# Transformer block with differential attention, gated recurrent mixing and product-key experts

A Trainium2 kernel in Tile, and a series of changes to it. Each change is traced through the code, then its result is given.

The kernel normalises 512 tokens, projects them, and runs a causal attention branch of eight heads and a gated recurrent branch of four heads, which it merges before a product-key expert layer. Every large matmul is three fp16 matmuls on operands that `split` cuts into a high and a low part. `Ordered` chains all TensorE instructions in the order of the code, and `Filler` slips projection groups, one generator at a time, between the steps of the attention and recurrent loops. Weights pass through tiles of pool `wts`, many large activations share the four slots of tag `big`, and PSUM tiles come from tags `mm`, `s`, `tr` and `o`. In the expert layer `u_pair` computes dense activations for pieces 0 to 79 into the DRAM tile `actd`, and `u_round` computes the rest.

## The inputs

The reference program's inputs, by name, type and shape:

~~~text
x: float32 [1, 512, 1024]
c: float32 [1, 1024]
w_ada: float32 [1, 1024, 6144]
b_ada: float32 [1, 6144]
w_in: float32 [1, 1024, 8200]
b_if: float32 [1, 2, 4]
conv_w: float32 [1, 4, 1024]
conv_b: float32 [1, 1024]
da_lambda: float32 [1, 4, 64]
da_subln_g: float32 [1, 128]
ml_norm_g: float32 [1, 1024]
w_br_attn: float32 [1, 1024, 1024]
w_br_mlstm: float32 [1, 1024, 1024]
w_out: float32 [1, 1024, 1024]
ln1_g: float32 [1, 1024]
ln1_b: float32 [1, 1024]
peer_wq: float32 [1, 1024, 1024]
peer_keys: float32 [1, 2, 128, 64]
peer_u: float32 [1, 16384, 1024]
peer_v: float32 [1, 16384, 1024]
ln2_g: float32 [1, 1024]
ln2_b: float32 [1, 1024]
~~~

## The kernel

This version passes the check below. Parts that the changes do not touch are left out, as marked.

~~~python
import numpy as np
import concourse.bacc as _bacc
import concourse.bass as bass
import concourse.tile as _tile
from concourse import mybir
from concourse.bass_utils import run_bass_kernel_spmd as _run
F32 = mybir.dt.float32
F16 = mybir.dt.float16
BF16 = mybir.dt.bfloat16
U32 = mybir.dt.uint32
AF = mybir.ActivationFunctionType
ALU = mybir.AluOpType
AX = mybir.AxisListType
PSUM = bass.MemoryType.PSUM
DRAM = bass.MemoryType.DRAM
D = 1024
T = 512
NT = 4
NJ = 8
HA = 8
HM = 4
ALPHA = 2.0 ** 0.25
EPS = 1e-5
NEG = -1.0e30
S_ACT = 16.0
S_W = 256.0
S_U = 64.0
S_V = 16.0
S_G = 4096.0
S_AT = 32768.0
S_Y = 4.0
S_WT = 4.0
Z = 1.0 / (S_ACT * S_W)
N1 = 80
TD = T - 128
GB_R = 2
DOT_S = 1
DOT_R = 1
SP_U = 3
SP_V = 1.0
OGN = [3, 3, 7, 7]
FILL_A = 2000
FILL_B = 2300
FILL_T = 1000
FILL_E = 1000
FILL_M = 2100
CONV_LATE = 4
FILL_G = 640
FILL_S = 4700
FILL_R = 1600
FILL_H = 7000
DBG = {}
class Ordered:
    def __init__(self, tc):
        self.tc, self.prev = tc, None
    def _link(self, r):
        i = r.ins
        if self.prev is not None:
            self.tc.add_manual_dep(
                i, self.prev.name,
                mybir.DependencyInfo(mybir.DependencyClass.NoSync, mybir.DependencyReason.DATA),
                reason="order")
        self.prev = i
    def before(self, r):
        self.tc.add_manual_dep(
            r.ins, self.prev.name,
            mybir.DependencyInfo(mybir.DependencyClass.NoSync, mybir.DependencyReason.DATA),
            reason="order")
    def matmul(self, *a, **k):
        self._link(self.tc.nc.tensor.matmul(*a, **k))
    def transpose(self, *a, **k):
        self._link(self.tc.nc.tensor.transpose(*a, **k))
def body(tc, x, c, w_ada, b_ada, wz, wif, b_if, conv_w, conv_b, lam, subg, mlg,
         wba, wbm, wout, ln1g, ln1b, wq, keys, u, v, urows, ln2g, ln2b, out):
    nc = tc.nc
    V, A, G = nc.vector, nc.scalar, nc.gpsimd
    pool = tc.tile_pool
    P = Ordered(tc)
    def dump(name, ap):
        if name in DBG:
            nc.sync.dma_start(DBG[name], ap)
    with pool(name="cst", bufs=1) as cst, pool(name="wts", bufs=1) as wts, \
            pool(name="keep", bufs=1) as keep, pool(name="bg", bufs=1) as bg, \
            pool(name="wk", bufs=1) as wk, pool(name="dr", bufs=1, space=DRAM) as dr, \
            pool(name="ps", bufs=1, space=PSUM) as psp:
        def big(shape, dt, name):
            return bg.tile(shape, dt, name=name, tag="big", bufs=4)
        def t4(name, shape=(128, 1024), dt=F32):
            return wk.tile(list(shape), dt, name=name, tag="t4", bufs=4)
        def t2(name, shape=(128, T), dt=F32):
            return wk.tile(list(shape), dt, name=name, tag="t2", bufs=6)
        def small(name, n, bufs=4, dt=F32):
            return wk.tile([128, n], dt, name=name, tag=name, bufs=bufs)
        def ps_mm():
            return psp.tile([128, 512], F32, name="mm", tag="mm", bufs=2)
        def ps_s():
            return psp.tile([128, 512], F32, name="s", tag="s", bufs=3)
        def ps_tr():
            return psp.tile([128, 4, 128], F32, name="tr", tag="tr", bufs=2)
        def ps_o():
            return psp.tile([128, 512], F32, name="o", tag="o", bufs=1)
        jp = cst.tile([128, 128], F32, name="jp", tag="jp")
        G.iota(jp, pattern=[[1, 128]], base=0, channel_multiplier=-1,
               allow_small_or_imprecise_dtypes=True)
        ident = cst.tile([128, 128], F32, name="ident")
        V.tensor_scalar(ident, jp, 0.0, None, op0=ALU.is_equal)
        identb = cst.tile([128, 128], BF16, name="identb")
        V.tensor_scalar(identb, jp, 0.0, None, op0=ALU.is_equal)
        tri = cst.tile([128, 128], F32, name="tri", tag="tri")
        V.tensor_scalar(tri, jp, 0.0, None, op0=ALU.is_ge)
        negT = cst.tile([128, 128], F32, name="negT", tag="negT")
        V.tensor_scalar(negT, jp, 0.0, NEG, op0=ALU.is_lt, op1=ALU.mult)
        negm = cst.tile([128, 128], BF16, name="negm")
        V.tensor_scalar(negm, jp, 0.0, NEG, op0=ALU.is_gt, op1=ALU.mult)
        ones = cst.tile([128, 128], F32, name="ones", tag="ones")
        V.memset(ones, 1.0)
        mhalf = cst.tile([128, 16], F32, name="mhalf")
        V.memset(mhalf, -0.5)
        def rsqrt(o, i):
            G.tensor_tensor(o, i, mhalf[:, :i.shape[1]], op=ALU.pow)
        def split(hi, lo, src, scale):
            A.activation(hi, src, AF.Copy, scale=scale)
            V.scalar_tensor_tensor(lo, src, scale, hi, op0=ALU.mult, op1=ALU.subtract)
        def load_w(piece, scale, cols=None):
            raw = wts.tile([128, 1024], F32, name="raw", tag="raw", bufs=3)
            nc.sync.dma_start(raw, piece)
            if cols is not None:
                V.tensor_mul(raw, raw, cols)
            hi = wts.tile([128, 1024], F16, name="whi", tag="whi", bufs=8)
            lo = wts.tile([128, 1024], F16, name="wlo", tag="wlo", bufs=8)
            split(hi, lo, raw, scale)
            return hi, lo
        def mm3_one(ps, op, first, last):
            ah, al, bh, bl = op
            P.matmul(ps, ah, bh, start=first, stop=False)
            P.matmul(ps, ah, bl, start=False, stop=False)
            P.matmul(ps, al, bh, start=False, stop=last)
        def mm3(ps, ops):
            n = len(ops)
            for i, op in enumerate(ops):
                mm3_one(ps, op, i == 0, i == n - 1)
        def mm3_gen(ps, ops):
            n = len(ops)
            for i, op in enumerate(ops):
                mm3_one(ps, op, i == 0, i == n - 1)
                yield 3 * op[2].shape[-1] / 2.4
        class Filler:
            def __init__(self):
                self.q = []
                self.done = set()
            def add(self, key, gen):
                self.q.append((key, gen))
            def step(self):
                while self.q:
                    key, g = self.q[0]
                    r = next(g, None)
                    if r is not None:
                        return r
                    self.done.add(key)
                    self.q.pop(0)
                return None
            def run(self, ns):
                while ns > 0:
                    r = self.step()
                    if r is None:
                        return
                    ns -= r
            def need(self, key):
                while key not in self.done:
                    if self.step() is None:
                        assert key in self.done, key
            def drain(self):
                while self.step() is not None:
                    pass
        F = Filler()
        def ln_stats(xt):
            st = wk.tile([128, 2, 6], F32, name="bst", tag="bst", bufs=2)
            for k in range(2):
                V.bn_stats(st[:, k], xt[:, k * 512:(k + 1) * 512])
            mv = small("mv", 2)
            V.bn_aggr(mv, st)
            ve = small("ve", 1)
            V.tensor_scalar(ve, mv[:, 1:2], EPS, None, op0=ALU.add)
            rs = small("rs", 1)
            rsqrt(rs, ve)
            return mv[:, 0:1], rs
        def normed(o, xt):
            mu, rs = ln_stats(xt)
            V.tensor_scalar(o, xt, mu, rs, op0=ALU.subtract, op1=ALU.mult)
        def ln_affine(o, xt, g, b):
            mu, rs = ln_stats(xt)
            V.scalar_tensor_tensor(o, xt, mu, g, op0=ALU.subtract, op1=ALU.mult)
            V.scalar_tensor_tensor(o, o, rs, b, op0=ALU.mult, op1=ALU.add)
        def normed_act(o, xt):
            mu, rs = ln_stats(xt)
            nb = small("nb", 1)
            V.scalar_tensor_tensor(nb, mu, -1.0, rs, op0=ALU.mult, op1=ALU.mult)
            A.activation(o, xt, AF.Identity, scale=rs, bias=nb)
        def zops(w, a, lo=0, hi=T):
            return [(w[0][:, j * 128:(j + 1) * 128], w[1][:, j * 128:(j + 1) * 128],
                     a[:, 0, j, lo:hi], a[:, 1, j, lo:hi]) for j in range(NJ)]
        def tok_op(a, w, j, t):
            ts = slice(t * 128, (t + 1) * 128)
            cs = slice((j % 2) * 512, (j % 2 + 1) * 512)
            return (a[:, 0, j, ts], a[:, 1, j, ts], w[j // 2][0][:, cs], w[j // 2][1][:, cs])
        cb = t4("cb")
        nc.sync.dma_start(cb, c.to_broadcast([128, 1024]))
        nx = big([128, NT, 1024], F32, "nx")
        for t in range(NT):
            nc.sync.dma_start(nx[:, t], x[t * 128:(t + 1) * 128])
        badac = cst.tile([128, 48], F32, name="badac")
        nc.sync.dma_start(badac, b_ada)
        def mod_cols(k, name, plus):
            return (cst.tile([128, 8], F32, name="mr" + name),
                    cst.tile([128, 8], F32, name="mc" + name), k, plus)
        def mod_col(m, j, w=None):
            raw_, o, k, plus = m
            if w is None:
                w = wts.tile([128, 1024], F32, name="wad", tag="raw", bufs=3)
            nc.sync.dma_start(w, w_ada[8 * k + j])
            V.scalar_tensor_tensor(w, w, 0.5, silc, op0=ALU.mult, op1=ALU.mult,
                                   accum_out=raw_[:, j:j + 1])
            V.scalar_tensor_tensor(o[:, j:j + 1], raw_[:, j:j + 1], plus,
                                   badac[:, 8 * k + j:8 * k + j + 1], op0=ALU.add, op1=ALU.add)
# ... lines 225 to 229 left out
        gt2 = mod_cols(5, "gt2", 0.0)
        def mod_apply(hT, j, ps, sc, sh, lo=0, hi=T):
            f = t2("hf")
            n = hi - lo
            A.activation(f[:, :n], ps, AF.Identity, scale=sc[1][:, j:j + 1], bias=sh[1][:, j:j + 1])
            split(hT[:, 0, j, lo:hi], hT[:, 1, j, lo:hi], f[:, :n], S_ACT)
        def gate_row(m, r):
            for hf in range(2):
                ps = ps_tr()
                for j in range(4):
                    P.transpose(ps[:, j], m[1][:, 4 * hf + j:4 * hf + j + 1].to_broadcast([128, 128]),
                                ident)
                A.activation(r[:, hf * 512:(hf + 1) * 512], ps.rearrange("p a b -> p (a b)"), AF.Copy)
        h2d = dr.tile([128, 1024], F32, name="h2d")
        with pool(name="fr", bufs=1) as fr:
            silc = fr.tile([128, 1024], F32, name="silc")
            A.activation(silc, cb, AF.Tanh, scale=0.5)
            V.scalar_tensor_tensor(silc, silc, 1.0, cb, op0=ALU.add, op1=ALU.mult)
            for t in range(NT):
                normed_act(nx[:, t], nx[:, t])
            h1T = big([128, 2, NJ, T], F16, "h1T")
            vA = keep.tile([128, 2, NT, 1024], F16, name="vA", tag="kA")
            def ev_v(t, b, ps):
                s = slice(b * 512, (b + 1) * 512)
                split(vA[:, 0, t, s], vA[:, 1, t, s], ps, Z * S_ACT)
            first = [(0, t) for t in range(4)] + [(1, t) for t in range(3)]
            fps = [ps_mm(), ps_mm(), ps_s(), ps_s(), ps_s(), ps_o(),
                   ps_tr().rearrange("p a b -> p (a b)")]
            wv = [[], []]
            def first_j(j):
                for (b, t), ps in zip(first, fps):
                    mm3_one(ps, tok_op(h1T, wv[b], j, t), j == 0, j == NJ - 1)
# ... lines 262 to 282 left out
            ld = cst.tile([128, 8], F32, name="ld")
# ... lines 284 to 291 left out
            ikl = cst.tile([128, 1], F32, name="ikl")
            V.tensor_scalar(ikl, ld[:, 5:6], 1.0, 512.0, op0=ALU.add, op1=ALU.mult)
            alf = cst.tile([128, 2], F32, name="alf")
            V.reciprocal(alf[:, 0:1], ikl)
            V.tensor_mul(alf[:, 1:2], ld[:, 4:5], alf[:, 0:1])
            sg = cst.tile([128, 1], F32, name="sg")
# ... lines 298 to 301 left out
            wifs = cst.tile([128, 2, 8, 8], F16, name="wifs")
            split(wifs[:, 0], wifs[:, 1], wifr.rearrange("p (a b) -> p a b", a=8), S_W)
            bifr = cst.tile([128, 8], F32, name="bifr")
            nc.sync.dma_start(bifr, b_if.to_broadcast([128, 8]))
            cw = cst.tile([128, 8, 4], F32, name="cw")
            nc.sync.dma_start(cw, conv_w)
            V.tensor_scalar(cw, cw, Z, None, op0=ALU.mult)
            cbi = cst.tile([128, 8], F32, name="cbi")
            nc.sync.dma_start(cbi, conv_b)
            mg = cst.tile([128, 8], F32, name="mg")
            nc.sync.dma_start(mg, mlg)
            V.tensor_scalar(mg, mg, 0.5 * S_Y, None, op0=ALU.mult)
            def tok_group(w, t, b, evict):
                ps = ps_mm()
                yield from mm3_gen(ps, [tok_op(h1T, w, j, t) for j in range(NJ)])
                evict(t, b, ps)
            def tok_block(p0, b, evict):
                w = [load_w(wz[p0 + 4 * b + k], S_W) for k in range(4)]
                for t in range(NT):
                    yield from tok_group(w, t, b, evict)
            def col_group(piece, evict):
                ps = ps_mm()
                yield from mm3_gen(ps, zops(load_w(piece, S_W), h1T))
                evict(ps)
            yaT = big([128, 2, HA, T], F16, "yaT")
            Q, K = {}, {}
            def ev_qk(dst, h, nm):
                def f(ps):
                    t_ = fr.tile([128, 2, T], F16, name=nm, tag="qk", bufs=10)
                    split(t_[:, 0], t_[:, 1], ps, Z * S_ACT)
                    dst[h] = t_
                return f
            SCO = 1.0 / (S_AT * S_ACT)
            st_ = {}
            def at_s(h, i):
# ... lines 337 to 339 left out
                if i == 0:
                    st_[h, "sums"] = wk.tile([128, 2, 4], F32, name="sums", tag="sums", bufs=3)
# ... lines 342 to 366 left out
            def at_t(h, i):
                a_ = st_[h, i]
                tp = ps_tr()
                for kt in range(i + 1):
                    P.transpose(tp[:, kt], a_[:, kt * 128:(kt + 1) * 128], ident)
                aT = fr.tile([128, 2, 4, 128], F16, name="aT", tag="aT", bufs=2)
                split(aT[:, 0, :i + 1], aT[:, 1, :i + 1], tp[:, :i + 1], S_AT)
                st_[h, i] = aT
            def at_v(h, i):
                if i == 0:
                    st_[h, "o"] = ps_o()
                ops, aT = st_[h, "o"], st_[h, i]
                hs = slice(h * 128, (h + 1) * 128)
                mm3(ops[:, i * 128:(i + 1) * 128],
                    [(aT[:, 0, kt], aT[:, 1, kt], vA[:, 0, kt, hs], vA[:, 1, kt, hs])
                     for kt in range(i + 1)])
                if i < NT - 1:
                    return
                ob = t2("ob", (128, 4, 128))
                A.activation(ob.rearrange("p a b -> p (a b)"), ops, AF.Copy, scale=SCO)
                sums = st_[h, "sums"]
                ss = small("ss", 16, 2)
                sq = small("sq", 128, 1, BF16)
                for k in range(NT):
                    A.activation(sq, ob[:, k], AF.Square, accum_out=ss[:, k:k + 1])
                kk, m1, rr = ss[:, 4:8], ss[:, 8:12], ss[:, 12:16]
                V.tensor_mul(rr, sums[:, 0], sums[:, 1])
                V.reciprocal(kk, rr)
                V.tensor_scalar(kk, kk, ikl, None, op0=ALU.mult)
                V.tensor_mul(m1, ss[:, 0:4], kk)
                V.tensor_mul(m1, m1, kk)
                V.tensor_scalar(m1, m1, 1.0 / 128.0, EPS, op0=ALU.mult, op1=ALU.add)
                rsqrt(rr, m1)
                V.tensor_mul(m1, rr, kk)
                for k in range(NT):
                    A.activation(ob[:, k], ob[:, k], AF.Copy, scale=m1[:, k:k + 1])
                st_[h, "ob"] = ob
            def at_y(h):
                ob = st_[h, "ob"]
                tp = ps_tr()
                for i in range(NT):
                    P.transpose(tp[:, i], ob[:, i], ident)
                tpf = tp.rearrange("p a b -> p (a b)")
                A.activation(yaT[:, 0, h], tpf, AF.Identity, scale=sg, bias=0.0)
                V.scalar_tensor_tensor(yaT[:, 1, h], tpf, sg, yaT[:, 0, h],
                                       op0=ALU.mult, op1=ALU.subtract)
            vM = keep.tile([128, 2, NT, HM, 258], F16, name="vM", tag="kB")
            V.memset(vM[:, 0, :, :, 256:257], S_ACT)
            V.memset(vM[:, 1, :, :, 256:257], 0.0)
            gt = cst.tile([128, 12, 4, 4], F32, name="gt")
            zif = cst.tile([128, 4, 8], F32, name="zif")
            ac = cst.tile([128, 4, 4, 4], F32, name="ac")
            nMT = fr.tile([4, 512], F32, name="nMT")
            ab, y_, r_, r2, s_, lf, b_, al, tmp, bL, fl = [gt[:, k] for k in range(11)]
            lff = lf.rearrange("p a b -> p (a b)")
            def gates_a():
                ps = ps_mm()
                for t in range(NT):
                    yield from mm3_gen(ps[:, 8 * t:8 * t + 8],
                                       [(h1T[:, 0, j, t * 128:(t + 1) * 128],
                                         h1T[:, 1, j, t * 128:(t + 1) * 128],
# ... lines 428 to 445 left out
            def gates_b():
                ps = ps_mm()
                P.matmul(ps[:, 0:16], tri, lff, start=True, stop=True)
                P.matmul(ps[:, 16:32], ones, lff, start=True, stop=True)
                V.tensor_copy(b_.rearrange("p a b -> p (a b)"), ps[:, 0:16])
                V.tensor_copy(bL.rearrange("p a b -> p (a b)"), ps[:, 16:32])
                V.tensor_sub(al, zif[:, :, 0:4], b_)
                for cp in range(4):
                    V.tensor_copy(ac[:, cp, cp], al[:, cp])
                    for cc in range(cp + 1, 4):
                        V.tensor_add(ac[:, cp, cc], ac[:, cp, cc - 1], bL[:, cc - 1])
                yield 100
            def gates_c():
                abT = [t2("abT", (4, 4, 128)) for _ in range(2)]
# ... lines 460 to 464 left out
                MT = t2("MT", (4, 4, 128))
                mp = small("mp", 4, 1)
                for cc in range(4):
                    V.tensor_tensor_scan(MT[:, cc], abT[0][:, cc], abT[0][:, cc],
                                         0.0 if cc == 0 else mp[0:4, cc - 1:cc],
                                         op0=ALU.max, op1=ALU.max)
                    V.tensor_add(mp[0:4, cc:cc + 1], MT[:, cc, 127:128], abT[1][:, cc, 127:128])
                V.tensor_scalar(nMT, MT.rearrange("p a b -> p (a b)"), -1.0, None, op0=ALU.mult)
                yield 500
            def gates_d():
                ps = ps_tr()
                for cc in range(4):
                    P.transpose(ps[:, cc, 0:4], nMT[:, cc * 128:(cc + 1) * 128], ident[0:4, 0:4])
                V.tensor_sub(fl, ps[:, :, 0:4], b_)
                V.tensor_scalar(fl, fl, 88.0, None, op0=ALU.min)
                A.activation(fl, fl, AF.Exp)
                yield 200
            def ev_vm(t, b, ps):
                pv = ps.rearrange("p (a b) -> p a b", a=2)
                split(vM[:, 0, t, 2 * b:2 * b + 2, 0:256], vM[:, 1, t, 2 * b:2 * b + 2, 0:256], pv,
                      Z * S_ACT)
            OG = []
            def ev_o(t, b, ps):
                if not OG:
                    OG.append(big([128, NT, 1024], F32, "og"))
                s = slice(b * 512, (b + 1) * 512)
                A.activation(OG[0][:, t, s], ps, AF.Tanh, scale=0.5 * Z)
                V.tensor_scalar(OG[0][:, t, s], OG[0][:, t, s], 1.0, None, op0=ALU.add)
            MQ, MK, MQK = {}, {}, []
            def ev_conv(dst, h, ch, nm):
                def f(ps):
                    a_ = t2("cva")
                    A.activation(a_, ps, AF.Identity, scale=cw[:, ch, 3:4], bias=cbi[:, ch:ch + 1])
                    for d in (1, 2, 3):
                        V.scalar_tensor_tensor(a_[:, d:], ps[:, :T - d], cw[:, ch, 3 - d:4 - d],
                                               a_[:, d:], op0=ALU.mult, op1=ALU.add)
                    th = t2("cvt")
                    A.activation(th, a_, AF.Tanh, scale=0.5)
                    V.scalar_tensor_tensor(a_, th, 1.0, a_, op0=ALU.add, op1=ALU.mult)
                    if not MQK:
                        MQK.append(big([128, 8, 2, T], F16, "mqk"))
                    t_ = MQK[0][:, ch]
                    split(t_[:, 0], t_[:, 1], a_, 0.5 * S_ACT)
                    dst[h] = t_
                return f
            PTs, NUM, YT, YB = {}, {}, {}, {}
            def ml_m(h):
                nM = ps_tr().rearrange("p a b -> p (a b)")
                P.matmul(nM, ident[0:4, h:h + 1].to_broadcast([4, 128]), nMT, start=True, stop=True)
                Es = []
                for cp in range(4):
                    E = t2("E")
                    V.scalar_tensor_tensor(E[:, :128], nM[:, cp * 128:(cp + 1) * 128],
                                           ac[:, cp, cp, h:h + 1], negT, op0=ALU.add, op1=ALU.add)
                    A.activation(E[:, :128], E[:, :128], AF.Exp)
                    for cc in range(cp + 1, 4):
                        A.activation(E[:, (cc - cp) * 128:(cc - cp + 1) * 128],
                                     nM[:, cc * 128:(cc + 1) * 128], AF.Exp,
                                     bias=ac[:, cp, cc, h:h + 1])
                    Es.append(E)
                PTs[h] = Es
            def ml_s(h, cp):
                q, k = MQ[h], MK[h]
                E = PTs[h][cp]
                n = 128 * (4 - cp)
                sm = ps_s()
                cs = slice(cp * 128, (cp + 1) * 128)
                mm3(sm[:, :n], [(k[:, 0, cs], k[:, 1, cs], q[:, 0, cp * 128:], q[:, 1, cp * 128:])])
                V.scalar_tensor_tensor(E[:, :n], sm[:, :n], 128.0 ** -0.5 / (S_ACT * S_ACT * 16.0),
                                       E[:, :n], op0=ALU.mult, op1=ALU.mult)
                pt = fr.tile([128, 2, T], F16, name="PT", tag="qk", bufs=10)
                split(pt[:, 0, :n], pt[:, 1, :n], E[:, :n], 1.0)
                PTs[h][cp] = pt
            def ml_v(h, cc):
                PT = PTs[h]
# ... lines 540 to 544 left out
                if cc == 0:
                    YB[h] = (t4("ymb", (128, 4, 256)), wk.tile([128, 6, 4], F32, name="q4", tag="q4",
                                                              bufs=2))
                yb, q4 = YB[h]
                A.activation(yb[:, cc], num[:, :256], AF.Copy)
# ... lines 550 to 552 left out
                if cc < 3:
                    return
                V.tensor_max(q4[:, 1], q4[:, 1], fl[:, :, h])
                V.reciprocal(q4[:, 2], q4[:, 1])
# ... lines 557 to 566 left out
            def ml_y(h):
                if not ymTl:
                    ymTl.append(keep.tile([128, 2, 8, T], F16, name="ymT", tag="kA"))
                ymT = ymTl[0]
                for s in range(2):
                    e = 2 * h + s
                    yt = ps_tr()
                    for cc in range(4):
                        P.transpose(yt[:, cc], YB[h][0][:, cc, s * 128:(s + 1) * 128], ident)
                    tpf = yt.rearrange("p a b -> p (a b)")
                    A.activation(ymT[:, 0, e], tpf, AF.Identity, scale=mg[:, e:e + 1], bias=0.0)
                    V.scalar_tensor_tensor(ymT[:, 1, e], tpf, mg[:, e:e + 1], ymT[:, 0, e],
                                           op0=ALU.mult, op1=ALU.subtract)
            yTl = []
            gsave = {}
            def merge_gate(j, br):
                def f(ps):
                    g_ = t2("gg")
                    A.activation(g_, ps, AF.Tanh, scale=0.5 * Z)
                    gsave[j, br] = g_
                return col_group(wz[48 + 2 * j + br], f)
            def merge_br(j, br):
                w_, src = ((wba, yaT), (wbm, ymTl[0] if ymTl else None))[br]
                ps = ps_s()
                yield from mm3_gen(ps, zops(load_w(w_[j], S_W), src))
                g_ = gsave[j, br]
                V.scalar_tensor_tensor(g_, g_, 1.0, ps, op0=ALU.add, op1=ALU.mult)
                if br == 1:
                    if not yTl:
                        yTl.append(big([128, 2, NJ, T], F16, "yT"))
                    acc = gsave[j, 0]
                    V.tensor_add(acc, acc, g_)
                    split(yTl[0][:, 0, j], yTl[0][:, 1, j], acc, 0.5 / S_W)
            def rest_of_v():
                for t in (3,):
                    yield from tok_group(wv[1], t, 1, ev_v)
            cur = {"n": 0, "w": None}
            def next_tok(p0, evict):
                n = cur["n"] % 8
                cur["n"] += 1
                b, t = divmod(n, 4)
                if t == 0:
                    cur["w"] = [load_w(wz[p0 + 4 * b + k], S_W) for k in range(4)]
                yield from tok_group(cur["w"], t, b, evict)
            F.add("v", rest_of_v())
            conv = [e for m in range(HM) for e in (
# ... lines 613 to 619 left out
                F.add(("k", h), col_group(wz[9 + 2 * h], ev_qk(K, h, "k")))
                if h in gates:
                    F.add("g%d" % h, gates[h]())
                if h > 0:
                    F.add(*vms.pop(0))
                    if len(conv) > CONV_LATE:
                        F.add(*conv.pop(0))
            F.add(*vms.pop(0))
            while len(conv) > CONV_LATE:
                F.add(*conv.pop(0))
            rest = conv + ogs if CONV_LATE < 4 else ogs[:4] + conv[:2] + ogs[4:] + conv[2:]
            for e in rest:
                F.add(*e)
            F.add("m", merge_gate(0, 0))
            F.add("m", merge_br(0, 0))
            F.add("m", merge_gate(0, 1))
            F.need(("k", 0))
            F.run(FILL_A)
            steps = [(h, i) for h in range(HA) for i in range(NT)]
            for n in range(len(steps) + 6):
                if n < len(steps):
                    h, i = steps[n]
                    F.need(("k", h))
                    at_s(h, i)
                F.run(FILL_B if n < len(steps) else FILL_T)
                if 0 <= n - 2 < len(steps):
                    at_t(*steps[n - 2])
                F.run(FILL_B if n < len(steps) else FILL_T)
                if 0 <= n - 3 < len(steps):
                    at_v(*steps[n - 3])
                if n == len(steps) + 1:
                    F.need(("mk", 0))
                    ml_m(0)
                m = n - 5
                if 0 <= m < len(steps) and steps[m][1] == NT - 1:
                    at_y(steps[m][0])
            dump("yaT", yaT)
            F.run(FILL_E)
            for h in range(HM + 1):
                if h < HM:
                    F.need(("mk", h))
                    for cp in range(4):
                        ml_s(h, cp)
                        F.run(FILL_M)
                    if h + 1 < HM:
                        ml_m(h + 1)
                if h > 0:
                    F.need(("og", OGN[h - 1]))
                    for cc in range(4):
                        ml_v(h - 1, cc)
                        F.run(FILL_M)
                if h > 1:
                    ml_y(h - 2)
            dump("zif", zif)
            F.drain()
            ml_y(HM - 1)
            dump("ymT", ymTl[0])
            for j in range(NJ):
                if j > 0:
                    F.add("m", merge_gate(j, 0))
                    F.add("m", merge_br(j, 0))
                    F.add("m", merge_gate(j, 1))
                F.add("m", merge_br(j, 1))
                for m in (gt1, sc2, sh2, gt2):
                    mod_col(m, j)
                F.drain()
            yT = yTl[0]
            dump("yT", yT)
            rows = big([128, 3, 1024], F32, "rows")
            g1r, lg, lb = rows[:, 0], rows[:, 1], rows[:, 2]
            nc.sync.dma_start(lg, ln1g.to_broadcast([128, 1024]))
            nc.sync.dma_start(lb, ln1b.to_broadcast([128, 1024]))
            ax1 = keep.tile([128, NT, 1024], F32, name="ax1", tag="kA")
            h2T = keep.tile([128, 2, NJ, T], F16, name="h2T", tag="kB")
            wo = [load_w(wout[k], S_W) for k in range(8)]
            n2 = big([128, NT, 1024], F32, "n2")
            def out_tile(t):
                xt = t4("xt2")
                nc.sync.dma_start(xt, x[t * 128:(t + 1) * 128])
                pre = t4("pre")
                for b in range(2):
                    s = slice(b * 512, (b + 1) * 512)
                    ps = ps_mm()
                    yield from mm3_gen(ps, [tok_op(yT, wo[4 * b:4 * b + 4], j, t)
                                            for j in range(NJ)])
                    if t == 0 and b == 0:
                        gate_row(gt1, g1r)
                    V.scalar_tensor_tensor(pre[:, s], ps, 1.0 / (S_Y * S_W), g1r[:, s],
                                           op0=ALU.mult, op1=ALU.mult)
                    V.scalar_tensor_tensor(pre[:, s], xt[:, s], ALPHA, pre[:, s],
                                           op0=ALU.mult, op1=ALU.add)
                ln_affine(pre, pre, lg, lb)
                normed(n2[:, t], pre)
                A.activation(ax1[:, t], pre, AF.Copy, scale=ALPHA)
            def h2_part(t0, t1, ns):
                for j in range(NJ):
                    ps = ps_tr()
                    for t in range(t0, t1):
                        P.transpose(ps[:, t], n2[:, t, j * 128:(j + 1) * 128], ident)
                    mod_apply(h2T, j, ps[:, t0:t1].rearrange("p a b -> p (a b)"), sc2, sh2,
                              t0 * 128, t1 * 128)
                    F.run(ns)
                F.drain()
            early = []
            def q_first(h):
                w = load_w(wq[h], S_W)
                ps = ps_mm() if h < 2 else ps_s()
                early.append((w, ps))
                yield from mm3_gen(ps[:, :256], zops(w, h2T, 0, 256))
            def q_more(h, t):
                w, ps = early[h]
                ts = slice(t * 128, (t + 1) * 128)
                yield from mm3_gen(ps[:, ts], zops(w, h2T, t * 128, (t + 1) * 128))
            qT = big([128, 8, 2, T], F16, "qT")
            for t in range(NT):
                F.add(("out", t), out_tile(t))
# ... lines 736 to 750 left out
            F.drain()
            dump("h2T", h2T)
            h2r, shr = t4("h2r"), t4("shr")
            gate_row(sc2, h2r)
            gate_row(sh2, shr)
            V.tensor_mul(h2r, h2r, n2[:, 0])
            V.tensor_add(h2r, h2r, shr)
            nc.scalar.dma_start(h2d, h2r)
            for h in range(8):
                if h < 4:
                    ps = early[h][1]
                else:
                    ps = ps_mm()
                    mm3(ps, zops(load_w(wq[h], S_W), h2T))
                split(qT[:, h, 0], qT[:, h, 1], ps, Z * S_ACT)
        actd = dr.tile([N1 // 2, 128, 2 * TD], F32, name="actd")
        gd = dr.tile([TD // 16, 16, 128, 128], F32, name="gd")
        RU = 1.0 / (S_ACT * S_U)
        eu = cst.tile([128, 128], U32, name="eu", tag="tri")
        ev = cst.tile([128, 128], U32, name="ev", tag="negT")
        gk0 = cst.tile([128, 128], F32, name="gk0", tag="ones")
        wg = cst.tile([128, 128], F32, name="wg", tag="jp")
        def u_gen(i2, dst):
            ps = ps_mm()
            yield from mm3_gen(ps[:, :TD], zops(load_w(u[i2], S_U), h2T, 128))
            A.activation(dst, ps[:, :TD], AF.Gelu, scale=RU)
        ring = {"n": 0}
        def fetch(table, e, k):
            b = ring["buf"]
            g_ = b[:, ring["n"] % b.shape[1]]
            ring["n"] += 1
            P.before(G.indirect_dma_start(out=g_, out_offset=None, in_=table,
                                          in_offset=bass.IndirectOffsetOnAxis(ap=e[:, k:k + 1], axis=0)))
            return g_
        def dots():
            for h in range(8):
                for k in range(16 * h, 16 * h + 16):
                    g_ = fetch(urows, eu, k)
                    V.scalar_tensor_tensor(g_, g_, 1.0, ring["h2r"], op0=ALU.mult, op1=ALU.mult,
                                           accum_out=wg[:, k:k + 1])
                    yield
                hs = slice(16 * h, 16 * h + 16)
                A.activation(wg[:, hs], wg[:, hs], AF.Gelu)
                V.tensor_mul(wg[:, hs], wg[:, hs], gk0[:, hs])
        credit = [0.0]
        def some(g, n):
            credit[0] += n
            while credit[0] >= 1:
                credit[0] -= 1
                next(g, None)
        dotg = dots()
        with pool(name="rt", bufs=1) as rt:
            ring["buf"] = rt.tile([128, GB_R, 1024], F32, name="gat")
            ring["h2r"] = rt.tile([128, 1024], F32, name="h2rr")
            nc.sync.dma_start(ring["h2r"], h2d)
            def rtile(name, shape, dt=F32, bufs=2):
                return rt.tile(shape, dt, name=name, tag=name, bufs=bufs)
            iot = rtile("iot", [128, 128, 16], F16, 1)
            G.iota(iot, pattern=[[1, 128], [0, 16]], base=0, channel_multiplier=0,
                   allow_small_or_imprecise_dtypes=True)
            iob = cst.tile([128, 128], F16, name="iob")
            G.iota(iob, pattern=[[1, 128]], base=0, channel_multiplier=0,
                   allow_small_or_imprecise_dtypes=True)
            ij = cst.tile([128, 16, 16], F16, name="ij")
            G.iota(ij, pattern=[[1, 16], [0, 16]], base=0, channel_multiplier=0,
                   allow_small_or_imprecise_dtypes=True)
            kr = small("kr", 128, 1)
            nc.sync.dma_start(kr, keys)
            kT = cst.tile([128, 2, 128], F16, name="kT")
            split(kT[:, 0], kT[:, 1], kr, S_ACT)
            def u_pair(k):
                a = t4("ast", (128, 2, TD))
                for i in range(2):
                    yield from u_gen(2 * k + i, a[:, i])
                nc.scalar.dma_start(actd[k], a.rearrange("p a b -> p (a b)"))
            for k in range(N1 // 2):
                F.add(("u", k), u_pair(k))
            def top16(vals, idx, src, work):
                V.max(vals[:, 0:8], src)
                V.max_index(idx[:, 0:8], vals[:, 0:8], src)
                V.match_replace(work, vals[:, 0:8], src, imm_value=-3.0e38)
                V.max(vals[:, 8:16], work)
                V.max_index(idx[:, 8:16], vals[:, 8:16], work)
            SB = {}
            def scores(t, hq, p):
                ts = slice(t * 128, (t + 1) * 128)
                r = slice(64 * p, 64 * p + 64)
                ps = ps_s()
                for k in range(4):
                    h = 4 * hq + k
                    mm3(ps[:, k * 128:(k + 1) * 128], [(qT[r, h, 0, ts], qT[r, h, 1, ts],
                                                       kT[r, 0], kT[r, 1])])
                sb = t2("sb", (128, 4, 128))
                A.activation(sb, ps.rearrange("p (a b) -> p a b", a=4), AF.Copy,
                             scale=1.0 / (S_ACT * S_ACT))
                SB[t, hq, p] = sb
            banks = [(hq, p) for hq in range(2) for p in range(2)]
            def route(t):
                sv = rtile("sv", [128, 16, 16])
                si = rtile("si", [128, 16, 16], U32)
                for n, (hq, p) in enumerate(banks):
# ... lines 852 to 860 left out
                    if t > 0:
                        some(dotg, DOT_S)
                    yield FILL_S
                cv = rtile("cv", [128, 8, 16], F32, 1)
                ci = rtile("ci", [128, 8, 16], U32, 1)
# ... lines 866 to 875 left out
                for h in range(8):
                    cw_ = rtile("cw_", [128, 80])
                    top16(cv[:, h], ci[:, h], cd[:, h], cw_)
                    if h % 4 == 3:
                        yield FILL_S
                gk = rtile("gk", [128, 8, 16])
                V.tensor_sub(gk, cv, cv[:, :, 0:1].to_broadcast([128, 8, 16]))
# ... lines 883 to 889 left out
                V.tensor_scalar(pair[:, 1], ci, 7, None, op0=ALU.bitwise_and)
                prf = rtile("prf", [128, 2, 8, 16], F16, 1)
                V.tensor_copy(prf, pair)
                ra, cb_ = prf[:, 0], prf[:, 1]
                e1 = rtile("e1", [128, 2, 8, 16], F16, 1)
                V.tensor_scalar(e1[:, 0], ra, 1.0, 8.0, op0=ALU.is_equal, op1=ALU.mult)
                V.scalar_tensor_tensor(e1[:, 1], ra, 9.0, cb_, op0=ALU.is_equal, op1=ALU.mult)
# ... lines 897 to 933 left out
                for g in range(9):
                    nxt = None
                    if g < 8:
# ... lines 937 to 940 left out
                        B = oh[:, 2].rearrange("p (t i) -> p t i", t=16)
# ... lines 942 to 981 left out
        with pool(name="vp", bufs=1) as vp:
            gat = big([128, 4, 1024], F32, "gat")
            accg = vp.tile([128, 1024], F32, name="accg")
            RV = 1.0 / (S_WT * S_V)
            order = list(range(N1 // 4, 32)) + list(range(N1 // 4))
            AT, GB = {}, {}
            def finish(t, o):
                V.tensor_add(o, o, ax1[:, t])
                ln_affine(o, o, lg, lb)
                nc.sync.dma_start(out[0, t * 128:(t + 1) * 128], o)
# ... lines 992 to 1006 left out
            def u_round(q_):
                at = vp.tile([128, 4, TD], F32, name="at", tag="at", bufs=2)
                AT[q_] = at
                if q_ < N1 // 4:
                    for k in range(2):
                        nc.sync.dma_start(at[:, 2 * k:2 * k + 2].rearrange("p a b -> p (a b)"),
                                          actd[2 * q_ + k])
                else:
                    for i in range(4):
                        for _ in u_gen(4 * q_ + i, at[:, i]):
                            pass
                        some(sp, SP_U - SP_V)
            ACC = [[ps_s(), ps_s()], [ps_s(), ps_o()],
                   [ps_tr().rearrange("p a b -> p (a b)") for _ in range(2)]]
            def v_round(q_, first, last):
# ... lines 1022 to 1030 left out
                for i in range(4):
                    V.tensor_tensor(at[:, i], at[:, i], gt_[:, :, 4 * (q_ % 2) + i], op=ALU.mult)
                    w = vp.tile([128, 2, TD], F16, name="w", tag="w", bufs=6)
# ... lines 1034 to 1049 left out
            def out_part(ops, i, tiles, start, stop):
                w, vv = ops[i]
                for t in tiles:
                    ts = slice(t * 128, (t + 1) * 128)
                    for b in range(2):
                        s = slice(b * 512, (b + 1) * 512)
                        mm3_one(ACC[t][b], (w[:, 0, ts], w[:, 1, ts], vv[0][:, s], vv[1][:, s]),
                                start, stop)
# ... lines 1058 to 1066 left out
    def colT(w):
        n = w.shape[1] // 128
        return a(w.reshape(8, 128, n, 128).transpose(2, 1, 0, 3).reshape(n, 128, 1024))
    def colB(w):
        n = w.shape[1] // 512
        return a(w.reshape(4, 2, 128, n, 512).transpose(3, 0, 2, 1, 4).reshape(4 * n, 128, 1024))
# ... lines 1073 to 1104 left out
_NAMES = ["x", "c", "w_ada", "b_ada", "wz", "wif", "b_if", "conv_w", "conv_b", "lam", "subg",
          "mlg", "wba", "wbm", "wout", "ln1g", "ln1b", "wq", "keys", "u", "v", "urows", "ln2g", "ln2b"]
def kernel(**inputs):
    arrs = layout(**inputs)
    nc = _bacc.Bacc("TRN2", target_bir_lowering=False, num_devices=1)
    aps = [nc.dram_tensor(f"in_{n}_dram", t.shape, mybir.dt.from_np(t.dtype),
                          kind="ExternalInput").ap() for n, t in zip(_NAMES, arrs)]
    out = nc.dram_tensor("out_0_dram", (1, T, D), F32, kind="ExternalOutput").ap()
    with _tile.TileContext(nc) as tc:
        body(tc, *aps, out)
    r = _run(nc, [{f"in_{n}_dram": t for n, t in zip(_NAMES, arrs)}], core_ids=[0])
    return r.results[0]["out_0_dram"]
~~~

## The check

Each version is built for the chip and then run in the instruction-level simulator with its race detector on. The run must end, and the outputs must be finite and agree with the reference within bounds. A version can fail by a data race (a PSUM bank conflict among them), a semaphore race, a deadlock, NaN or inf, wrong values, a read of memory that it has not written, or a refusal by the build. The simulator fills memory that was never written with NaN and refuses most reads of bytes that still belong to an earlier tile. Tile gives a tile its slot at its first write; tiles of one tag take their slots in the order in which the code first writes them, while other ready work may be reordered; a deadlock over slots is found when the kernel is built.

## Change 1, to the kernel above

~~~diff
--- before.py
+++ after.py
@@ -34,6 +34,9 @@
 N1 = 80
 TD = T - 128
 GB_R = 2
+NP = 80
+PRE_A = 1
+PRE_M = 5
 DOT_S = 1
 DOT_R = 1
 SP_U = 3
@@ -126,10 +129,28 @@
             nc.sync.dma_start(raw, piece)
             if cols is not None:
                 V.tensor_mul(raw, raw, cols)
-            hi = wts.tile([128, 1024], F16, name="whi", tag="whi", bufs=8)
-            lo = wts.tile([128, 1024], F16, name="wlo", tag="wlo", bufs=8)
-            split(hi, lo, raw, scale)
-            return hi, lo
+            w = wts.tile([128, 2, 1024], F16, name="w2", tag="w2", bufs=8)
+            split(w[:, 0], w[:, 1], raw, scale)
+            return w[:, 0], w[:, 1]
+        us = dr.tile([max(NP, 1), 128, 2, 1024], F16, name="us")
+        pre = [0]
+        def presplit(n):
+            for _ in range(n):
+                k = pre[0]
+                if k >= NP:
+                    return
+                pre[0] += 1
+                raw = wts.tile([128, 1024], F32, name="raw", tag="raw", bufs=3)
+                P.before(nc.sync.dma_start(raw, u[k]))
+                w = wts.tile([128, 2, 1024], F16, name="w2", tag="w2", bufs=8)
+                split(w[:, 0], w[:, 1], raw, S_U)
+                nc.scalar.dma_start(us[k], w)
+        def load_u(k):
+            if k >= NP:
+                return load_w(u[k], S_U)
+            w = wts.tile([128, 2, 1024], F16, name="w2", tag="w2", bufs=8)
+            nc.sync.dma_start(w, us[k])
+            return w[:, 0], w[:, 1]
         def mm3_one(ps, op, first, last):
             ah, al, bh, bl = op
             P.matmul(ps, ah, bh, start=first, stop=False)
@@ -647,6 +668,7 @@
                 F.run(FILL_B if n < len(steps) else FILL_T)
                 if 0 <= n - 3 < len(steps):
                     at_v(*steps[n - 3])
+                presplit(int((n + 1) * PRE_A) - int(n * PRE_A))
                 if n == len(steps) + 1:
                     F.need(("mk", 0))
                     ml_m(0)
@@ -682,7 +704,9 @@
                 F.add("m", merge_br(j, 1))
                 for m in (gt1, sc2, sh2, gt2):
                     mod_col(m, j)
+                presplit(PRE_M)
                 F.drain()
+            presplit(NP)
             yT = yTl[0]
             dump("yT", yT)
             rows = big([128, 3, 1024], F32, "rows")
@@ -772,7 +796,7 @@
         wg = cst.tile([128, 128], F32, name="wg", tag="jp")
         def u_gen(i2, dst):
             ps = ps_mm()
-            yield from mm3_gen(ps[:, :TD], zops(load_w(u[i2], S_U), h2T, 128))
+            yield from mm3_gen(ps[:, :TD], zops(load_u(i2), h2T, 128))
             A.activation(dst, ps[:, :TD], AF.Gelu, scale=RU)
         ring = {"n": 0}
         def fetch(table, e, k):
~~~

The change merges `whi` and `wlo` into one `w2` tile, and adds `presplit`, which splits pieces of `u` early into the DRAM tile `us`, from which `load_u` feeds `u_gen`. Two things are to be checked: whether every `w2` and `raw` slot that `presplit` takes can be freed by work traced before it, and whether each `us[k]` is written before `load_u` reads it.

`presplit` loads, splits and stores one piece per loop pass, so a `w2` tile of its own has no access left to trace when the next is first written. `F` runs one generator at a time. In the attention loop the other live `w2` tiles are at most the four of `cur["w"]` and one of a suspended `col_group`: five of 8 slots. In the merge loop `F.drain()` has ended all earlier groups. The last access of a tile of tag `raw` is its own `split`, or in `mod_col` its one product, so three slots suffice. `P.before` names a TensorE instruction already traced. Every slot is freed by earlier work.

The attention loop makes 32 + 6 = 38 trips of one piece, the merge loop 8 × 5 = 40, and `presplit(NP)` adds two, so `pre[0]` reaches 80. `u_pair`, traced afterwards, reads pieces 0 to 79; for 80 to 127 `load_u` calls `load_w`. The Trainium skill's page "DMA: Bandwidth & Descriptors" says that only a completion semaphore orders a DMA behind another's write. `us` is a tracked tile of `dr`, so each load waits for its store.

Verdict: it passes the check.

Result: the version passed the check.

## Change 2, on top of change 1

~~~diff
--- before.py
+++ after.py
@@ -34,8 +34,10 @@
 N1 = 80
 TD = T - 128
 GB_R = 2
-NP = 80
+NP = 50
 PRE_A = 1
+PRE_N = 30
+PRE_L = 60
 PRE_M = 5
 DOT_S = 1
 DOT_R = 1
@@ -132,24 +134,25 @@
             w = wts.tile([128, 2, 1024], F16, name="w2", tag="w2", bufs=8)
             split(w[:, 0], w[:, 1], raw, scale)
             return w[:, 0], w[:, 1]
-        us = dr.tile([max(NP, 1), 128, 2, 1024], F16, name="us")
+        us = dr.tile([max(NP, 1), 128, 2048], F16, name="us")
         pre = [0]
+        pbuf = [None]
         def presplit(n):
             for _ in range(n):
                 k = pre[0]
-                if k >= NP:
+                if k >= NP or pbuf[0] is None:
                     return
                 pre[0] += 1
-                raw = wts.tile([128, 1024], F32, name="raw", tag="raw", bufs=3)
+                b = pbuf[0]
+                raw, w = b[:, k % 2], b[:, 2 + k % 2].bitcast(F16)
                 P.before(nc.sync.dma_start(raw, u[k]))
-                w = wts.tile([128, 2, 1024], F16, name="w2", tag="w2", bufs=8)
-                split(w[:, 0], w[:, 1], raw, S_U)
+                split(w[:, 0:1024], w[:, 1024:2048], raw, S_U)
                 nc.scalar.dma_start(us[k], w)
         def load_u(k):
             if k >= NP:
                 return load_w(u[k], S_U)
             w = wts.tile([128, 2, 1024], F16, name="w2", tag="w2", bufs=8)
-            nc.sync.dma_start(w, us[k])
+            nc.sync.dma_start(w.rearrange("p a b -> p (a b)"), us[k])
             return w[:, 0], w[:, 1]
         def mm3_one(ps, op, first, last):
             ah, al, bh, bl = op
@@ -507,6 +510,7 @@
             OG = []
             def ev_o(t, b, ps):
                 if not OG:
+                    pbuf[0] = None
                     OG.append(big([128, NT, 1024], F32, "og"))
                 s = slice(b * 512, (b + 1) * 512)
                 A.activation(OG[0][:, t, s], ps, AF.Tanh, scale=0.5 * Z)
@@ -656,6 +660,7 @@
             F.add("m", merge_gate(0, 1))
             F.need(("k", 0))
             F.run(FILL_A)
+            pbuf[0] = big([128, 4, 1024], F32, "pre")
             steps = [(h, i) for h in range(HA) for i in range(NT)]
             for n in range(len(steps) + 6):
                 if n < len(steps):
@@ -668,7 +673,8 @@
                 F.run(FILL_B if n < len(steps) else FILL_T)
                 if 0 <= n - 3 < len(steps):
                     at_v(*steps[n - 3])
-                presplit(int((n + 1) * PRE_A) - int(n * PRE_A))
+                if n < PRE_N:
+                    presplit(int((n + 1) * PRE_A) - int(n * PRE_A))
                 if n == len(steps) + 1:
                     F.need(("mk", 0))
                     ml_m(0)
@@ -695,6 +701,7 @@
             dump("zif", zif)
             F.drain()
             ml_y(HM - 1)
+            pbuf[0] = big([128, 4, 1024], F32, "pre")
             dump("ymT", ymTl[0])
             for j in range(NJ):
                 if j > 0:
@@ -706,7 +713,9 @@
                     mod_col(m, j)
                 presplit(PRE_M)
                 F.drain()
-            presplit(NP)
+            presplit(PRE_L)
+            assert pre[0] >= NP, pre[0]
+            pbuf[0] = None
             yT = yTl[0]
             dump("yT", yT)
             rows = big([128, 3, 1024], F32, "rows")
~~~

The change lowers `NP` to 50, moves the buffers of `presplit` into two successive `pre` tiles of tag `big`, and bounds its calls with `PRE_N`, `PRE_L` and `pbuf`. Two things are to be checked: whether all `us[k]` with `k` below `NP` are written before `load_u` reads them, and whether each `pre` tile's last access is traced before the first write that needs its slot.

`k = pre[0]` rises by one per piece, and `presplit` returns early only at `NP` or while `pbuf[0]` is `None`. After the second `pre` is set, the merge loop offers 8 × 5 = 40 pieces and `presplit(PRE_L)` offers 60, which alone exceeds `NP` = 50. Pieces 0 to 49 are thus stored before `u_pair` is traced, and the tracked tile `us` makes each load wait for its store. Columns 0:1024 hold the high part and 1024:2048 the low part, which is the order of `"p a b -> p (a b)"`. From 50 on, `load_u` calls `load_w`.

Tag `big` has 4 slots. When `og` is first written, `h1T`, `mqk` and `yaT` still have accesses to come. `pbuf[0] = None` stands in front of that write, so the first `pre` has none and its slot goes to `og`. The last `ml_s` and `ml_v` calls stand before the second `pre`, which finishes `mqk` and `og`; `h1T`, `yaT`, `pre` and `yT` then make four. `rows` is first written after `presplit(PRE_L)`, and so after the last access to the second `pre`.

Verdict: it passes the check.

Result: the version passed the check.

## Change 3, on top of change 2

~~~diff
--- before.py
+++ after.py
@@ -510,7 +510,6 @@
             OG = []
             def ev_o(t, b, ps):
                 if not OG:
-                    pbuf[0] = None
                     OG.append(big([128, NT, 1024], F32, "og"))
                 s = slice(b * 512, (b + 1) * 512)
                 A.activation(OG[0][:, t, s], ps, AF.Tanh, scale=0.5 * Z)
~~~

The change removes the line in `ev_o` that set `pbuf[0]` to `None` before `og` is made, so `presplit` keeps using the first `pre` tile until `PRE_N` ends it. Two things are to be checked: whether `pre[0]` still reaches `NP` with each `us[k]` written once, and whether the last access to that `pre` tile is traced before the first write of the `big` tile needing its slot.

`k = pre[0]` is read and raised once per piece, so no `us[k]` is stored twice. With the second `pre` set, the merge loop offers 40 pieces and `presplit(PRE_L)` 60, more than `NP` = 50, so the count is reached.

Each trip calls `F.run(FILL_B)` twice, and 2300 ns rounds up to four operands of 640 ns, so a trip advances about one eight-operand group. Ahead of the first `og` group stand, besides the gates, 26: q and k of heads 1 to 7, eight `vms`, four `conv`. `og` is first written by n = 27, while `presplit` uses the first `pre` until n = 29. `h1T`, `mqk`, `yaT` and `pre` all have accesses to come: four holders of four `big` slots.

`pre` is freed after the piece of n = 29, whose load `P.before` puts behind the last traced matmul. `_link` chains the matmuls, and by then the third `og` group needs a third `mm` tile. Both `mm` slots hold `og` groups whose `AF.Tanh` waits for `og`. The Tanh waits for `pre`, `pre` for the matmuls, and the matmuls for the Tanh.

Verdict: it deadlocks.

Result: the version deadlocked.

~~~text
DeadlockException: Deadlock detected!
Tile w2_3353 (needed by I-3354, InstActivation from kernel.py::127) is waiting for a slot of tag 'w2' (without tag= or offset=, a tile's tag is its name) of pool 'wts' (bufs=8); all of that tag's slots are held by w2_2845, w2_2850, w2_2855, w2_2860, w2_3164, w2_3244, w2_3343, w2_3348.
Tile og_2928 (needed by I-2929, InstActivation from kernel.py::515) is waiting for a slot of tag 'big' of pool 'bg' (bufs=4); all of that tag's slots are held by h1T_168, mqk_1059, pre_794, yaT_556.
Tile raw_3642 (needed by I-3643, InstDMACopy from kernel.py::131) is waiting for a slot of tag 'raw' (without tag= or offset=, a tile's tag is its name) of pool 'wts' (bufs=3); all of that tag's slots are held by raw_3351, raw_3356, raw_3586.
[cut]
~~~

## Change 4, on top of change 1

~~~diff
--- before.py
+++ after.py
@@ -34,7 +34,7 @@
 N1 = 80
 TD = T - 128
 GB_R = 2
-NP = 80
+NP = 40
 PRE_A = 1
 PRE_M = 5
 DOT_S = 1
@@ -704,9 +704,7 @@
                 F.add("m", merge_br(j, 1))
                 for m in (gt1, sc2, sh2, gt2):
                     mod_col(m, j)
-                presplit(PRE_M)
                 F.drain()
-            presplit(NP)
             yT = yTl[0]
             dump("yT", yT)
             rows = big([128, 3, 1024], F32, "rows")
~~~

The change lowers `NP` to 40 and removes both `presplit` calls around the merge loop, leaving only the calls in the attention loop. Two things are to be checked: whether the remaining calls write every `us[k]` that `load_u` reads, and whether the `w2` slots taken by `presplit` in the attention loop are freed by work traced before the next tile that needs them.

One call is left, `presplit(int((n + 1) * PRE_A) - int(n * PRE_A))`, which with `PRE_A` = 1 gives one piece per trip. `steps` has 8 × 4 = 32 entries and the loop is `range(len(steps) + 6)`, so n runs from 0 to 37 and `us[0]` to `us[37]` are stored. `load_u` tests only `k >= NP`, with `NP` = 40, and never looks at `pre[0]`. `u_pair(19)` runs `u_gen(38)` and `u_gen(39)`, and both take the branch `nc.sync.dma_start(w, us[k])`. `us[38]` and `us[39]` have no writer, so there is also no store for these loads to wait on.

In the attention loop each `w2` of `presplit` ends at its store to `us[k]`, traced in the same pass. The other live tiles are at most four of `cur["w"]` and one of a suspended `col_group`, five of 8 slots, so that place holds and the build completes.

The load of `us[38]` then fetches a whole piece of DRAM that was never written, which the simulator has filled with NaN.

Verdict: it produces NaN or inf.

Result: the version produced NaN or inf.

~~~text
NonfiniteError: us_91 has 262144 nan elements, 100%
~~~
